# A change to a kernel

A Trainium2 kernel in Tile for eight cores. Each change is traced through the code before it is run; then its result is given, and at the end why.

## The inputs

From the reference program:

~~~python
D_MODEL = 1024
BATCH = 1
SEQ = 256
DEPTH = 1
DEC_BATCH = 1
DEC_SEQ = 4096
PAST_LEN = 512
GRID_W = 64
CHUNK = 128
ROWS_PER_CHUNK = CHUNK // GRID_W
D_MIX = D_MODEL
D_A = D_MIX // 2
D_B = D_MIX - D_A
HEAD_A = 64
H_A = D_A // HEAD_A
H_B = 8
HEAD_B = D_B // H_B
LORA_W = 64
LORA_A = 64
D_IN = 3 * D_A + D_A + 2 * LORA_W + 2 * LORA_A + 3 * D_B
NORM_EPS = 1e-6
GN_EPS = 6.4e-4
DECAY_OFFSET = 0.5
L2_EPS = 1e-12
kernel_name = 'bidir_rwkv7_chunk_gmlp_hybrid_step'
_drawn_inputs = setup_float32
def setup_float32(seed: int = 0) -> dict:
    key = jax.random.key(0)
    ks = jax.random.split(key, 32)
    f32 = jnp.float32
    nrm = lambda k, shape, s: s * jax.random.normal(k, shape, f32)
    st_shape = (DEC_BATCH, DEPTH, H_A, HEAD_A, HEAD_A)
    return {
        'x_prompt': nrm(ks[0], (BATCH, SEQ, D_MODEL), 1.0),
        'x_sample': nrm(ks[1], (DEC_BATCH, DEC_SEQ, D_MODEL), 1.0),
        'c': nrm(ks[2], (DEC_BATCH, D_MODEL), 1.0),
        'state_fwd': nrm(ks[3], st_shape, 1.0),
        'state_bwd': nrm(ks[4], st_shape, 1.0),
        'c_ctx': nrm(ks[5], (D_MODEL,), 1.0),
        'ln_pre': 1.0 + nrm(ks[6], (DEPTH, D_MODEL), 0.05),
        'ln_post': 1.0 + nrm(ks[7], (DEPTH, D_MODEL), 0.05),
        'w_mod': nrm(ks[8], (DEPTH, D_MODEL, 3 * D_MODEL), 0.5 * D_MODEL ** -0.5),
        'b_mod': nrm(ks[9], (DEPTH, 3 * D_MODEL), 0.02),
        'w_in': nrm(ks[10], (DEPTH, D_MODEL, D_IN), D_MODEL ** -0.5),
        'ts_mu': 0.25 + nrm(ks[11], (DEPTH, 2, 3 * D_A), 0.1),
        'w0': nrm(ks[12], (DEPTH, 2, D_A), 0.5),
        'w_up': nrm(ks[13], (DEPTH, 2, LORA_W, D_A), 0.5 * LORA_W ** -0.5),
        'a0': nrm(ks[14], (DEPTH, 2, D_A), 0.2),
        'a_up': nrm(ks[15], (DEPTH, 2, LORA_A, D_A), 0.5 * LORA_A ** -0.5),
        'k_k': 0.85 + nrm(ks[16], (DEPTH, 2, D_A), 0.05),
        'k_a': 1.0 + nrm(ks[17], (DEPTH, 2, D_A), 0.05),
        'r_k': nrm(ks[18], (DEPTH, 2, H_A, HEAD_A), 0.1),
        'gn_w': 1.0 + nrm(ks[19], (DEPTH, D_A), 0.05),
        'gn_b': nrm(ks[20], (DEPTH, D_A), 0.02),
        'sgu_ln_g': 1.0 + nrm(ks[21], (DEPTH, D_B), 0.05),
        'sgu_ln_b': nrm(ks[22], (DEPTH, D_B), 0.02),
        'w_s': nrm(ks[23], (DEPTH, H_B, CHUNK, CHUNK), CHUNK ** -0.5),
        'b_s': 1.0 + nrm(ks[24], (DEPTH, H_B, CHUNK), 0.1),
        'w_out': nrm(ks[25], (DEPTH, D_MIX, D_MODEL), D_MIX ** -0.5),
    }
def setup_float32(seed=0):
    import zlib
    import numpy as np
    out = dict(_drawn_inputs(seed))
    spreads = {}
    factors = {'state_fwd': 8.0,
     'state_bwd': 8.0,
     'ln_post': 3.847,
     'gn_w': 7.265,
     'gn_b': 40.31,
     'sgu_ln_g': 6.514,
     'sgu_ln_b': 36.21,
     'b_s': 3.208,
     'r_k': 3.412}
    for name, (base, spread) in spreads.items():
        noise = np.random.default_rng([zlib.crc32(name.encode()), seed]).standard_normal(out[name].shape)
        drawn = base * np.exp(spread * noise) if base else spread * noise
        out[name] = __import__('jax').numpy.asarray(drawn.astype(out[name].dtype))
    for name, factor in factors.items():
        out[name] = (out[name] * factor).astype(out[name].dtype)
    return out
def setup_inputs():
    return {k: jnp.asarray(v).astype(jnp.bfloat16) for k, v in setup_float32(0).items()}
~~~

## The kernel

This version passes the check below. Parts that the changes do not touch are left out, as marked.

~~~python
import math
import numpy as np
import ml_dtypes
import concourse.bass as bass
import concourse.tile as tile
from concourse import mybir
from concourse.kernels.custom_comms.mesh import tile_mesh_allgather_device
BF = mybir.dt.bfloat16
F32 = mybir.dt.float32
ACT = mybir.ActivationFunctionType
ALU = mybir.AluOpType
EG = [list(range(8))]
L = 546
PO = 514
NC = 9
CK = 64
CDEC = math.exp(-0.5)
def input_shard_spec():
    m = ("core_a", "core_b", "hbm")
    return {"w_mod": (None, None, m), "b_mod": (None, m)}
def _consts():
    P = np.arange(128)
    t = P % 64
    cols = {}
    arrs = []
    off = 0
    def add(name, a):
        nonlocal off
        a = np.asarray(a, np.float32).reshape(128, -1)
        cols[name] = (off, a.shape[1])
        arrs.append(a)
        off += a.shape[1]
    add("ident", np.eye(128))
    c = np.arange(64)
    add("i64", (t[:, None] == c[None, :]))
    lt = (c[None, :] < t[:, None]).astype(np.float32)
    gt = (c[None, :] > t[:, None]).astype(np.float32)
    ge = (c[None, :] >= t[:, None]).astype(np.float32)
    le = (c[None, :] <= t[:, None]).astype(np.float32)
    top = (P < 64)[:, None]
    def vari(a, b):
        return [a, b, np.where(top, a, b)]
    def dbl(a):
        return np.concatenate([a, a], 1)
    add("mN", np.concatenate([dbl(x) for x in vari(-lt, -gt)], 1))
    add("mNT", np.concatenate([dbl(x) for x in vari(-gt, -lt)], 1))
    add("mQ", np.concatenate([dbl(x) for x in vari(ge, le)], 1))
    add("mK", np.concatenate([dbl(x) for x in (-lt, -lt, -gt, -gt, -lt, -gt)], 1))
    blk64 = (P[:, None] // 64 == P[None, :] // 64)
    add("tri", np.concatenate([blk64 & (P[:, None] <= P[None, :]), blk64 & (P[:, None] >= P[None, :])], 1))
    cnt = np.zeros((128, 2, 544))
    tt = np.arange(544)
    cnt[0, 0] = tt % 64 + 1
    cnt[0, 1] = np.where(tt < 512, 64 - tt % 64, 32 - tt % 32)
    add("cnt", cnt)
    add("ones", np.ones((128, 128)))
    blk = (P[:, None] // 64 == P[None, :] // 64).astype(np.float32)
    add("blk", blk)
    add("cen", np.eye(128) - blk / 64)
    sk = np.zeros((128, 8, 16))
    for d in range(2):
        for j in range(4):
            for e in range(2):
                sk[64 * e:64 * e + 64, d * 4 + j, d * 8 + 2 * j + e] = 1
    add("selk", sk)
    sg = np.zeros((128, 4, 8))
    for m in range(4):
        for f in range(2):
            sg[64 * f:64 * f + 64, m, 2 * m + f] = 1 / 64
    add("selg", sg)
    skT = np.zeros((128, 1024))
    for r in range(16):
        skT[r, 64 * r:64 * r + 64] = 1
    add("selkT", skT)
    sgT = np.zeros((128, 512))
    for r in range(8):
        sgT[r, 64 * r:64 * r + 64] = 1
    add("selgT", sgT)
    return np.concatenate(arrs, 1).astype(ml_dtypes.bfloat16), cols
def _flags():
    f = np.ones((8, 4), np.float32)
    f[0, 0] = 0
    f[7, 1] = 0
    f[0, 2] = 0
    f[7, 3] = 0
    return f.astype(ml_dtypes.bfloat16)
def kernel(tc, ins, outs):
    nc = tc.nc
    PE, V, S, G = nc.tensor, nc.vector, nc.scalar, nc.gpsimd
    load = {"a": 0.0, "v": 0.0}
    def ncols(ap):
        n = 1
        for s in ap.shape[1:]:
            n *= s
        return n
    def evac(out, in_, eng=None):
        n = ncols(in_)
        ca, cv = 190 + 0.83 * n, 70 + 1.04 * n
        if eng is None:
            eng = "a" if load["a"] + ca <= load["v"] + cv else "v"
        if eng == "a":
            load["a"] += ca
            return S.copy(out, in_)
        load["v"] += cv
        return V.tensor_copy(out, in_)
    def act(out, in_, func, **kw):
        load["a"] += 200 + 0.83 * ncols(in_)
        return S.activation(out, in_, func, **kw)
    def tt(out, a, b, op=ALU.mult, eng=None, psum=False):
        if eng is G:
            return G.tensor_tensor(out, a, b, op=op)
        load["v"] += 70 + (1.04 if psum else 0.55) * ncols(out)
        return V.tensor_tensor(out, a, b, op=op)
    def mm(out, lhsT, rhs, start=True, stop=True):
        return PE.matmul(out, lhsT, rhs, start=start, stop=stop, skip_group_check=True)
    NOS = mybir.DependencyInfo(mybir.DependencyClass.NoSync, mybir.DependencyReason.DATA)
    def sep(prev):
        w = PE.ldweights(ident[:])
        for p in prev:
            tc.add_manual_dep(w.ins, p.ins.name, NOS, reason="row tiles share a bank")
        return w
    def after(insts, w):
        for p in insts:
            tc.add_manual_dep(p.ins, w.ins.name, NOS, reason="row tiles share a bank")
    xs, xp = ins["x_sample"], ins["x_prompt"]
    w_in, w_out = ins["w_in"], ins["w_out"]
    out_p, out_s, out_f, out_b = outs
    pid = nc.partition_id()
    carr, ccol = _consts()
    ctab = nc.inline_tensor(carr, name="ctab")
    ftab = nc.inline_tensor(_flags(), name="ftab")
    from contextlib import ExitStack
    top = ExitStack()
    pers = top.enter_context(tc.sbuf_pool(name="pers", bufs=1))
    ps = top.enter_context(tc.psum_pool(name="ps", bufs=1))
    def mmt(name="mm"):
        return ps.tile([128, 1024], F32, tag="mm", bufs=4, name=name)
    cst = pers.tile([128, carr.shape[1]], BF, name="cst")
    nc.sync.dma_start(cst[:], ctab[:, :])
    def C(name):
        o, n = ccol[name]
        return cst[:, o:o + n]
    class _I:
        def __getitem__(self, k):
            return C("ident")[k] if k != slice(None) else C("ident")
    ident = _I()
    idn = C("ident")
    i64 = C("i64")
    flg = pers.tile([128, 4], BF, name="flg")
    nc.sync.dma_start(flg[:], ftab[bass.ds(pid, 1), :].to_broadcast([128, 4]))
    epsn = pers.tile([128, 4], F32, name="epsn")
    V.memset(epsn[:, 0:1], 1e-6)
    V.memset(epsn[:, 1:2], 6.4e-4)
    V.memset(epsn[:, 2:3], 1e-12)
    V.memset(epsn[:, 3:4], 4e-6)
    p1 = ExitStack()
    wp = p1.enter_context(tc.sbuf_pool(name="wp", bufs=1))
    hT = wp.tile([128, 8, 548], BF, name="hT")
    eps_ = ExitStack()
    ep = eps_.enter_context(tc.sbuf_pool(name="ep", bufs=1))
    prow = ep.tile([128, 128], BF, name="prow")
    V.memset(prow[:], 0.0)
    R = {}
    nrow = 0
    def ld(name, ap, n):
        nonlocal nrow
        R[name] = nrow
        nc.scalar.dma_start(prow[nrow:nrow + n, :], ap)
        nrow += n
    ld("c", ins["c"].rearrange("o (r p) -> (o r) p", p=128), 8)
    ld("cc", ins["c_ctx"].rearrange("(r p) -> r p", p=128), 8)
    ld("bmod", ins["b_mod"].rearrange("o (r p) -> (o r) p", p=128), 3)
    ld("lnpre", ins["ln_pre"].rearrange("o (r p) -> (o r) p", p=128), 8)
    ld("lnpost", ins["ln_post"].rearrange("o (r p) -> (o r) p", p=128), 8)
    ld("a0", ins["a0"].rearrange("o d (r p) -> (o d r) p", p=128), 8)
    ld("kk", ins["k_k"].rearrange("o d (r p) -> (o d r) p", p=128), 8)
    ld("ka", ins["k_a"].rearrange("o d (r p) -> (o d r) p", p=128), 8)
    ld("rk", ins["r_k"].rearrange("o d (r e) p -> (o d r) (e p)", e=2), 8)
    ld("lng", ins["sgu_ln_g"].rearrange("o (r p) -> (o r) p", p=128), 4)
    for d in range(2):
        ld("mu%d" % d, ins["ts_mu"][:, d, 0:1024].rearrange("o (r p) -> (o r) p", p=128), 8)
    for d in range(2):
        ld("muv%d" % d, ins["ts_mu"][:, d, 1024:1536].rearrange("o (r p) -> (o r) p", p=128), 4)
    ld("gnb", ins["gn_b"].rearrange("o (r p) -> (o r) p", p=128), 4)
    pps = mmt("pps")
    ppsb = pps[:].bitcast(BF)
    PE.transpose(ppsb[:, 0:128], prow[:], idn)
    prm = pers.tile([128, 128], F32, name="prm")
    V.tensor_copy(prm[:], ppsb[:, 0:128])
    def pr(name, i, n=1):
        return prm[:, R[name] + i:R[name] + i + n]
    wm = ep.tile([128, 8, 384], BF, name="wm")
    nc.sync.dma_start(wm[:], ins["w_mod"][0].rearrange("(k p) n -> p k n", p=128))
    thc = ep.tile([128, 16], F32, name="thc")
    S.activation(thc[:], pr("c", 0, 16), ACT.Tanh, scale=0.5)
    sc = ep.tile([128, 8, 2], BF, name="sc")
    V.scalar_tensor_tensor(sc[:].rearrange("p k w -> p w k"), thc[:].rearrange("p (w k) -> p w k", w=2), 1.0,
                           pr("c", 0, 16).rearrange("p (w k) -> p w k", w=2), op0=ALU.add, op1=ALU.mult)
    mps = mmt("mps")
    for j in range(3):
        for k in range(8):
            mm(mps[:, 2 * j:2 * j + 2], wm[:, k, 128 * j:128 * j + 128], sc[:, k, :], start=(k == 0), stop=(k == 7))
    mmine = pers.tile([128, 6], F32, name="mmine")
    for j in range(3):
        V.tensor_scalar(mmine[:, 2 * j:2 * j + 2], mps[:, 2 * j:2 * j + 2], 0.5, pr("bmod", j), op0=ALU.mult, op1=ALU.add)
    mall = pers.tile([128, 8, 6], F32, name="mall")
    tile_mesh_allgather_device(tc, mall[:], mmine[:], "R p f -> S p R f", replica_groups=EG)
    mv = mall[:].rearrange("p r (j w) -> p w (r j)", j=3)
    shift = pers.tile([128, 2, 8], F32, name="shift")
    V.tensor_copy(shift[:], mv[:, :, 0:8])
    asc = pers.tile([128, 2, 8], F32, name="asc")
    V.scalar_tensor_tensor(asc[:], mv[:, :, 8:16], 1.0, pr("lnpre", 0, 8).unsqueeze(1).to_broadcast([128, 2, 8]),
                           op0=ALU.add, op1=ALU.mult)
    gp = pers.tile([128, 2, 8], F32, name="gp")
    tt(gp[:], mv[:, :, 16:24], pr("lnpost", 0, 8).unsqueeze(1).to_broadcast([128, 2, 8]))
    xt = [ep.tile([128, 1024], BF, name="xt%d" % i) for i in range(5)]
    for i in range(4):
        nc.sync.dma_start(xt[i][:], xs[0, bass.ds(pid * 512 + 128 * i, 128), :])
    V.memset(xt[4][:], 0.0)
    nc.sync.dma_start(xt[4][0:32, :], xp[0, bass.ds(pid * 32, 32), :])
    nc.sync.dma_start(xt[4][32:33, :], xp[0, bass.ds((pid * 32 + 255) % 256, 1), :])
    nc.sync.dma_start(xt[4][33:34, :], xp[0, bass.ds((pid * 32 + 32) % 256, 1), :])
    nc.sync.dma_start(xt[4][34:35, :], xs[0, bass.ds((pid * 512 + 4095) % 4096, 1), :])
    nc.sync.dma_start(xt[4][35:36, :], xs[0, bass.ds((pid * 512 + 512) % 4096, 1), :])
    ssq = ep.tile([128, 8], F32, name="ssq")
    xn = []
    for i in range(5):
        junk = ep.tile([128, 1024], BF, tag="junk", bufs=2, name="junk")
        S.activation(junk[:], xt[i][:], ACT.Square, accum_out=ssq[:, i:i + 1])
    rsx = ep.tile([128, 8], F32, name="rsx")
    S.activation(rsx[:, 0:5], ssq[:, 0:5], ACT.Sqrt, scale=1.0 / 1024, bias=epsn[:, 0:1])
    V.reciprocal(rsx[:, 0:5], rsx[:, 0:5])
    for i in range(5):
        t = ep.tile([128, 1024], BF, tag="xn%d" % i, name="xn")
        V.tensor_scalar(t[:], xt[i][:], rsx[:, i:i + 1], None, op0=ALU.mult)
        xn.append(t)
    for k in range(8):
        tp = mmt("tp")
# ... lines 239 to 251 left out
    def wload(name, c0, n):
        t = wp.tile([128, 8, 512], BF, tag="win", bufs=3, name="win")
        nc.sync.dma_start(t[:, :, 0:n], w_in[0, :, c0:c0 + n].rearrange("(k p) n -> p k n", p=128))
        wpieces[name] = t
    def proj(wfn):
        pt = mmt("pj")
        for k in range(8):
            mm(pt[:, 0:512], wfn(k), hT[:, k, 0:512], start=(k == 0), stop=(k == 7))
            mm(pt[:, 512:548], wfn(k), hT[:, k, 512:548], start=(k == 0), stop=(k == 7))
        return pt
    def c1(name, j):
        return lambda k: wpieces[name][:, k, 128 * j:128 * j + 128]
    mu = [[None] * 12 for _ in range(3)]
    muc = wp.tile([128, 3, 12], F32, name="muc")
# ... lines 266 to 270 left out
    def mkdg(base):
        dg = wp.tile([128, 12, 128], BF, tag="dg", bufs=2, name="dg")
        for i in range(12):
            a, b = i % 3, base + i // 3
            G.tensor_scalar(dg[:, i, :], idn, muc[:, a, b:b + 1], 0.0, op0=ALU.mult, op1=ALU.add)
        return dg
    act_p = ExitStack()
    rkvp = act_p.enter_context(tc.sbuf_pool(name="rkvp", bufs=1))
    rT = rkvp.tile([128, 4, L], BF, name="rT")
    kT = rkvp.tile([128, 4, L], BF, name="kT")
    vT = pers.tile([128, 4, L], BF, name="vT")
    def shifted(dst, dg, j, wfn):
        pt = proj(wfn)
        pre = wp.tile([128, 548], BF, tag="pre", bufs=2, name="pre")
        evac(pre[:], pt[:, 0:548])
        st = mmt("st")
        for a, o in ((2, 1), (0, 0), (1, 2)):
            mm(st[:, 0:512], dg[:, 3 * j + a, :], pre[:, o:o + 512], start=(a == 2), stop=(a == 1))
            mm(st[:, 512:546], dg[:, 3 * j + a, :], pre[:, o + 512:o + 546], start=(a == 2), stop=(a == 1))
        evac(dst[:, j, :], st[:, 0:L])
# ... lines 291 to 297 left out
    wup = wp.tile([128, 2, 512], BF, name="wup")
    aup = wp.tile([128, 2, 512], BF, name="aup")
    w0r = wp.tile([128, 2, 512], BF, name="w0r")
# ... lines 301 to 307 left out
    twd = wp.tile([128, L], BF, name="twd")
    act(twd[:], pt[:, 1:547], ACT.Tanh)
    pt = proj(c1("lo", 1))
    adT = wp.tile([128, L], BF, name="adT")
    evac(adT[:], pt[:, 1:547])
    tok = [(128 * i, 128) for i in range(4)] + [(PO, 32)]
    dgr = mkdg(0)
    for j in range(4):
# ... lines 316 to 323 left out
    dps = ExitStack()
    dp = dps.enter_context(tc.sbuf_pool(name="dp", bufs=1))
    sqk = dp.tile([128, 4, L], BF, tag="tha", name="sqk")
    tt(sqk[:], kT[:], kT[:])
    kkp = wp.tile([128, 8], F32, name="kkp")
    V.tensor_tensor(kkp[:], pr("kk", 0, 8), pr("kk", 0, 8), op=ALU.mult)
    k2s = wp.tile([128, 8, 16], BF, name="k2s")
    tt(k2s[:], C("selk").rearrange("p (a b) -> p a b", a=8), kkp[:].unsqueeze(2).to_broadcast([128, 8, 16]))
    kkrow = wp.tile([16, 1024], BF, name="kkrow")
    nc.scalar.dma_start(kkrow[:], ins["k_k"].rearrange("o d n -> o (d n)").to_broadcast([16, 1024]))
    sTk = wp.tile([16, 1024], BF, name="sTk")
# ... lines 335 to 339 left out
    rs16 = wp.tile([16, L], F32, name="rs16")
    act(rs16[:], pt[0:16, 0:L], ACT.Sqrt, bias=epsn[0:16, 2:3])
    V.reciprocal(rs16[:], rs16[:])
    rs16b = wp.tile([16, L], BF, name="rs16b")
    V.tensor_copy(rs16b[:], rs16[:])
    KR = pers.tile([128, 2, 4, 2, 576], BF, name="KR")
    BK = pers.tile([128, 2, 4, 2, 576], BF, name="BK")
    for t in (KR, BK):
        G.memset(t[:, :, :, :, 544:576], 0.0)
    GC = pers.tile([128, 2, 4, NC], F32, name="GC")
    rkd = rkvp.tile([128, 2, 4, L], BF, name="rkd")
    kac = wp.tile([128, 2, 8], F32, name="kac")
    V.tensor_scalar(kac[:, 0, :], pr("ka", 0, 8), 0.5, None, op0=ALU.mult)
    V.tensor_scalar(kac[:, 1, :], pr("ka", 0, 8), -0.5, 1.0, op0=ALU.mult, op1=ALU.add)
    a0h = wp.tile([128, 8], F32, name="a0h")
    V.tensor_scalar(a0h[:], pr("a0", 0, 8), 0.5, None, op0=ALU.mult)
    def s16(ap):
        return ap.rearrange("p j (c t) -> p j c t", t=64)
    for d in range(2):
        tha = dp.tile([128, 4, L], BF, tag="tha", name="tha")
        fk = dp.tile([128, 4, L], BF, tag="fk", name="fk")
        kk = dp.tile([128, 4, L], BF, tag="kk", name="kk")
        E = dp.tile([128, 4, NC, 65], BF, tag="E", name="E")
        ei = dp.tile([128, 4, 544], BF, tag="ei", name="ei")
        th = dp.tile([128, 5, 512], BF, tag="th", name="th")
        for i, (t0, n) in enumerate(tok):
            pt = mmt("lw")
            mm(pt[0:n, 0:512], twd[:, t0:t0 + n], wup[:, d, :], start=True, stop=False)
            mm(pt[0:n, 0:512], C("ones")[:, 0:n], w0r[:, d, :], start=False, stop=True)
            act(th[0:n, i, :], pt[0:n, 0:512], ACT.Tanh, scale=0.5)
# ... lines 370 to 413 left out
    mixT = pers.tile([128, 8, L], BF, name="mixT")
    rkb = wp.tile([128, 8, 128], BF, name="rkb")
    tt(rkb[:], C("blk").unsqueeze(1).to_broadcast([128, 8, 128]), pr("rk", 0, 8).unsqueeze(2).to_broadcast([128, 8, 128]))
    sza = pers.tile([128, 4, L], BF, name="sza")
    bon = pers.tile([128, 4, L], BF, name="bon")
    def silu2(dst, pt):
        t = wp.tile([128, L], BF, tag="tz", bufs=2, name="tz")
        act(t[:], pt[:, 1:547], ACT.Tanh, scale=0.5)
        load["v"] += 70 + 1.04 * L
        V.scalar_tensor_tensor(dst, t[:], 1.0, pt[:, 1:547], op0=ALU.add, op1=ALU.mult)
# ... lines 424 to 433 left out
    wst = wp.tile([128, 8, 128], BF, name="wst")
    wsTs = wp.tile([128, 8, 128], BF, name="wsTs")
# ... lines 436 to 441 left out
    wsp = wp.tile([32, 8, 128], BF, name="wsp")
    nc.scalar.dma_start(wsp[:], ins["w_s"][0, :, bass.ds((pid * 32) % 128, 32), :].rearrange("g p q -> p g q"))
    wsTp = wp.tile([128, 8, 32], BF, name="wsTp")
    pt = mmt("wt2")
# ... lines 446 to 449 left out
    bsr = wp.tile([128, 8, 128], BF, name="bsr")
    bsp = wp.tile([128, 8, 32], BF, name="bsp")
    G.memset(bsr[:], 0.0)
    G.memset(bsp[:], 0.0)
    nc.scalar.dma_start(bsr[0:1], ins["b_s"][:, :, :])
    nc.scalar.dma_start(bsp[0:1], ins["b_s"][:, :, bass.ds((pid * 32) % 128, 32)])
    lnb = wp.tile([128, 512], BF, name="lnb")
    nc.scalar.dma_start(lnb[:], ins["sgu_ln_b"][:, :].to_broadcast([128, 512]))
    Cs = wp.tile([128, 4, 128], BF, name="Cs")
    Cp = wp.tile([128, 4, 32], BF, name="Cp")
# ... lines 460 to 470 left out
    vn = wp.tile([128, 5, 512], BF, name="vn")
    mvs = wp.tile([128, 5, 2], F32, name="mvs")
    for i, (t0, n) in enumerate([(1 + 128 * i, 128) for i in range(4)] + [(515, 32)]):
        pt = mmt("vb")
        for k in range(8):
            mm(pt[0:n, 0:512], hT[:, k, t0:t0 + n], wpieces["vb"][:, k, :], start=(k == 0), stop=(k == 7))
        st6 = wp.tile([128, 6], F32, tag="st6", bufs=2, name="st6")
        V.bn_stats(st6[0:n], pt[0:n, 0:512])
        V.bn_aggr(mvs[0:n, i, :], st6[0:n])
        rs = wp.tile([128, 1], F32, tag="rs1", bufs=2, name="rs")
# ... lines 481 to 484 left out
    vmine = nc.dram_tensor("vmine", [32, 512], BF)
    vall = nc.dram_tensor("vall", [8, 32, 512], BF)
    nc.sync.dma_start(vmine[:, :], vn[0:32, 4, :])
    tile_mesh_allgather_device(tc, vall[:, :, :], vmine[:, :], replica_groups=EG)
    vnp = wp.tile([128, 512], BF, name="vnp")
    nc.sync.dma_start(vnp[:], vall[:, :, :].rearrange("r t c -> (r t) c")[bass.ds((pid // 4) * 128, 128), :])
    for ct in range(4):
        uz = wp.tile([128, L], BF, tag="uz", bufs=2, name="uz")
# ... lines 493 to 501 left out
        sg = wp.tile([128, 544], BF, tag="sg", bufs=2, name="sg")
# ... lines 503 to 510 left out
    lps = ExitStack()
    late = lps.enter_context(tc.sbuf_pool(name="late", bufs=1))
    yac = late.tile([128, 4, 544], F32, name="yac")
    RP = late.tile([128, 2, 4, 544], BF, name="RP")
    GSm = late.tile([128, 2, 2, 4, 128], BF, name="GSm")
    gps = ExitStack()
    gp_ = gps.enter_context(tc.sbuf_pool(name="gp_", bufs=1))
    mN, mNT, mQ = (C(n).rearrange("p (v n) -> p v n", v=3) for n in ("mN", "mNT", "mQ"))
    mK = C("mK").rearrange("p (v s n) -> p v s n", v=3, s=2)
    def gt(shape, tag, bufs=2):
        return gp_.tile(shape, BF, tag=tag, bufs=bufs, name=tag)
# ... lines 522 to 530 left out
    for i in range(5):
# ... lines 532 to 537 left out
        else:
            G.memset(t[:], 0.0)
            for s in range(2):
                for j in range(4):
                    mm(pt[64 * s:64 * s + 32, 128 * j:128 * j + 128], vT[:, j, PO:PO + 32], idn)
                evac(t[64 * s:64 * s + 32].rearrange("p j e n -> p (j e n)"), pt[64 * s:64 * s + 32, 0:512])
        vA.append(t)
    H2 = [slice(0, 64), slice(64, 128)]
    seen = set()
    state = [SP0[:, 0], SP0[:, 1]]
    def hgroup(tile_i, dd, P0):
        prompt = tile_i == 4
        ds = [0, 1] if prompt else [dd, dd]
        cols = [512, 512] if prompt else [128 * tile_i, 128 * tile_i + 64]
        va = vA[tile_i]
        mv_ = 2 if prompt else dd
        cs_ = [slice(c, c + 64) for c in cols]
        UN = [(f, e, jj) for e in range(2) for f in range(2) for jj in range(2)]
# ... lines 556 to 559 left out
        for j in range(4):
            f, jj = j % 2, j // 2
            for s in range(2):
                for e in range(2):
                    r, cc, d = H2[e], cs_[s], ds[s]
                    mm(vx[H2[s], e, :, f, jj, :], BK[r, d, j, 0, cc], KR[r, d, j, :, cc])
                    mm(vy[H2[s], e, 0, f, jj, :], KR[r, d, j, 0, cc], BK[r, d, j, 0, cc])
                    mm(vy[H2[s], e, 1, f, jj, :], BK[r, d, j, 1, cc], KR[r, d, j, 1, cc])
        nA = gt([128, 2, 2, 4, 64], "nA")
        qk = gt([128, 2, 2, 2, 4, 64], "qk")
        def fe(ap):
            return ap.rearrange("p e f jj n -> p f e (jj n)")
        def du(ap):
            return ap.rearrange("p f (e jj) n -> p f e (jj n)", e=2)
        def mb(m):
            return m.unsqueeze(1).unsqueeze(1).to_broadcast([128, 2, 2, 128])
# ... lines 576 to 580 left out
        def level(src, kX, kT, kXT, lev):
# ... lines 582 to 587 left out
            for p in range(2):
                if lev < 5:
                    views.append(q[p][:, 0:768].rearrange("p (k u n) -> p k u n", k=3, u=4))
                else:
                    views.append(q5[:, 512 * p:512 * p + 256].rearrange("p (u n) -> p u n", u=4).unsqueeze(1))
            first = {}
            def go(p, h, bank, out, lhsT, rhs):
                k_ = (p, h, bank)
                mm(out, lhsT, rhs, start=k_ not in first, stop=True)
                first[k_] = 1
            for h in range(2):
                for u in range(4):
                    for p in range(2):
                        P = H2[p]
                        v = views[p]
                        o = H2[h]
                        X, XT = src[P, h, kX, u, :] if kX is not None else None, src[P, h, kXT, u, :]
# ... lines 605 to 633 left out
        for j in range(4):
            f, jj = j % 2, j // 2
            for s in range(2):
                for e in range(2):
                    r, cc, d = H2[e], cs_[s], ds[s]
                    mm(va_[H2[f], e, s, jj, :], KR[r, d, j, 0, cc], BK[r, d, j, 1, cc])
        nAk = gt([128, 2, 4, 64], "nAk")
        tt(nAk[:].rearrange("p s (e jj) n -> p e s (jj n)", e=2), va_.rearrange("p e s jj n -> p e s (jj n)"),
# ... lines 642 to 657 left out
        for j in range(4):
            f, jj = j % 2, j // 2
            for s in range(2):
                mm(vc[H2[f], s, jj, :], KR[:, ds[s], j, 0, cs_[s]], idn)
        kA = gt([128, 2, 2, 128], "kA")
        evac(kA[:].rearrange("p s jj n -> p (s jj n)"), qc[:, 0:512])
# ... lines 664 to 697 left out
        else:
            rh = KR[:, dd, :, 1, cols[0]:cols[0] + 128].rearrange("p (jj f) n -> p f jj n", f=2)
            tt(Rb[:].rearrange("p f jj s n -> p f jj (s n)"), rh, vk[:, :, 0].rearrange("p f jj s n -> p f jj (s n)"), op=ALU.subtract, psum=True)
        for hh in range(2):
            r = H2[hh]
            tt(P0[r, :, :, :, r].rearrange("p f jj s n -> p f (jj s) n"),
               idn[r, r].unsqueeze(1).unsqueeze(1).to_broadcast([64, 2, 4, 64]),
               vk[r, :, 1].rearrange("p f jj s n -> p f (jj s) n"), op=ALU.subtract, psum=True)
        zA = gt([128, 2, 2, 4, 64], "zA")
        tt(zA[:].rearrange("p f k u n -> p f (k u n)"), qk[:, :, 1].rearrange("p f k u n -> p f (k u n)"),
           q2[:].rearrange("p (f n) -> p f n", f=2), op=ALU.add, psum=True)
        yield
        q = mmt("h")
        vh = q[:].rearrange("p (s x) -> p s x", s=2)[:, :, 0:256].rearrange("p s (j n) -> p s j n", j=4)
        for e in range(2):
            for j in range(4):
                f, jj = j % 2, j // 2
                for s in range(2):
                    mm(vh[H2[e], s, j, :], zA[H2[s], f, 1, 2 * e + jj, :], va[H2[s], j, e, :])
        H = gt([128, 2, 4, 64], "H")
        evac(H[:].rearrange("p s j n -> p s (j n)"), q[:].rearrange("p (s x) -> p s x", s=2)[:, :, 0:256])
        py = mmt("y")
        vyy = py[:].rearrange("p (s a j n) -> p s a j n", s=2, a=2, j=4)
        m1 = []
        for e in range(2):
            for j in range(4):
                f, jj = j % 2, j // 2
                for s in range(2):
                    m1.append(mm(vyy[H2[e], s, 0, j, :], va[H2[s], j, e, :], zA[H2[s], f, 0, 2 * e + jj, :], start=(j == 0), stop=False))
        yield
        pc = mmt("ch")
        SPg = gt([128, 2, 4, 128], "SPg%d" % dd)
        start_st = {}
        order = [0, 1] if prompt or dd == 0 else [1, 0]
        for k, s in enumerate(order):
            d = ds[s]
            pv = pc[:, 512 * k:512 * k + 512].rearrange("p (j n) -> p j n", j=4)
            cur_st = SP0[:, d] if prompt else state[d]
            m1.append(mm(pv[:, :, 0:64], idn, H[:, s], start=True, stop=False))
            for j in range(4):
                f, jj = j % 2, j // 2
                m1.append(mm(pv[:, j, :], P0[:, f, jj, s, :], cur_st[:, j, :], start=False, stop=True))
            start_st[s] = cur_st
            ch = 8 if prompt else 2 * tile_i + s
            last = (not prompt) and k == 1 and tile_i == (3 if dd == 0 else 0)
            dst = GSm[:, 1, d] if prompt else GSm[:, 0, d] if last else SPg[:, k]
            tt(dst, pv, GC[:, d, :, ch].unsqueeze(2).to_broadcast([128, 4, 128]), psum=True)
            if not prompt:
                state[d] = dst
            if k == 0:
                yield
        prev = m1
        for e in range(2):
            w = sep(prev)
            r = H2[e]
            curm = []
            for s in range(2):
                for j in range(4):
                    f, jj = j % 2, j // 2
                    for a in range(2):
                        curm.append(mm(vyy[r, s, a, j, :], start_st[s][r, j, 64 * a:64 * a + 64], Rb[r, f, jj, s, :], start=False, stop=True))
            after(curm, w)
            prev = curm
        if prompt:
            evac(yac[:, :, 512:544], vyy[:, 0, 0, :, 0:32])
            tt(yac[:, :, 512:544], yac[:, :, 512:544], vyy[:, 1, 0, :, 0:32], op=ALU.add, psum=True)
            for s in range(2):
                evac(RP[:, s, :, 512:544], vyy[:, s, 1, :, 0:32])
        else:
            ya = yac[:, :, cols[0]:cols[0] + 128].rearrange("p j (s n) -> p s j n", s=2)
            if tile_i in seen:
                tt(ya, ya, vyy[:, :, 0], op=ALU.add, psum=True)
            else:
                seen.add(tile_i)
                evac(ya, vyy[:, :, 0])
            evac(RP[:, dd, :, cols[0]:cols[0] + 128].rearrange("p j (s n) -> p s j n", s=2), vyy[:, :, 1])
        yield
    for gs in ([hgroup(4, 0, P0s[2])],) + tuple([hgroup(i, 0, P0s[0]), hgroup(3 - i, 1, P0s[1])] for i in range(4)):
        live = list(gs)
        while live:
            for g_ in list(live):
                try:
                    next(g_)
                except StopIteration:
                    live.remove(g_)
    GSx = late.tile([128, 2, 2, 4, 128], BF, name="GSx")
    gfl = GSm[:].rearrange("p a d j n -> p (a d j) n")
    gxl = GSx[:].rearrange("p a d j n -> p (a d j) n")
    V.tensor_copy(gxl[:, :, 0:64], gfl[:, :, 0:64])
    pt = mmt("pst")
    pb = pt[:].bitcast(BF)[:, 0:1024].rearrange("p (u n) -> p u n", n=64)
    prev = []
    for hh in range(2):
        r = slice(64 * hh, 64 * hh + 64)
        w = sep(prev) if hh else None
        cur = [PE.transpose(pb[r, u, :], gfl[r, u, 64:128], idn[r, r]) for u in range(16)]
        if w is not None:
            after(cur, w)
        prev = cur
    evac(gxl[:, :, 64:128], pb)
    gps.close()
    xps = ExitStack()
    xpp = xps.enter_context(tc.sbuf_pool(name="xpp", bufs=1))
    wo = xpp.tile([128, 8, 1024], BF, name="wo")
    nc.scalar.dma_start(wo[:], w_out[0].rearrange("(k p) n -> p k n", p=128))
    GSa = xpp.tile([128, 8, 2048], BF, name="GSa")
    tile_mesh_allgather_device(tc, GSa[:], GSx[:].rearrange("p a d j n -> p (a d j n)"), "R p f -> S p R f", replica_groups=EG)
    ga = GSa[:].rearrange("p r (a d j n) -> p r a d j n", a=2, d=2, j=4)
    hist = xpp.tile([128, 9, 2, 2, 4, 64], BF, name="hist")
    G.memset(hist[:, 0, 1], 0.0)
    s0 = xpp.tile([64, 2, 8, 64], BF, name="s0")
    for d, nm in ((0, "state_fwd"), (1, "state_bwd")):
        nc.scalar.dma_start(s0[:, d], ins[nm][0, 0].rearrange("h v k -> v h k"))
    pt = mmt("s0")
    pb = pt[:].bitcast(BF)[:, 0:512].rearrange("p (d j n) -> p d j n", d=2, j=4)
    for d in range(2):
        for j in range(4):
            PE.transpose(pb[:, d, j, :], s0[:, d, 2 * j:2 * j + 2, :].rearrange("v h k -> v (h k)"), idn[0:64, 0:64])
    V.tensor_copy(hist[:, 0, 0], pb)
    for i in range(8):
        pt = mmt("pf")
        pv = pt[:].rearrange("p (a d j n) -> p a d j n", a=2, d=2, j=4)
        prev = []
        for ph in range(2):
            w = sep(prev) if ph else None
            cur = []
            for a in range(2):
                e = (a + ph) % 2
                r = slice(64 * e, 64 * e + 64)
                for d in range(2):
                    rr = i if d == 0 else 7 - i
                    for j in range(4):
                        cur.append(mm(pv[r, a, d, j, :], ga[r, rr, a, d, j, 64:128], hist[r, i, a, d, j, :], start=True, stop=True))
            if w is not None:
                after(cur, w)
            prev = cur
        for d in range(2):
            rr = i if d == 0 else 7 - i
            tt(hist[:, i + 1, :, d], pv[:, :, d], ga[:, rr, :, d, :, 0:64], op=ALU.add, psum=True)
    pt = mmt("fs")
    pb = pt[:].bitcast(BF)[:, 0:1024].rearrange("p (d j n) -> p d j n", d=2, j=4)
    for d in range(2):
        for j in range(4):
            PE.transpose(pb[0:64, d, j, :], hist[:, 8, 1, d, j, :], idn)
    fin = xpp.tile([64, 2, 8, 64], BF, name="fin")
    V.tensor_copy(fin[:].rearrange("p d (j e) n -> p d j (e n)", e=2), pb[0:64])
    nc.scalar.dma_start(out_f[0, 0].rearrange("h v k -> v h k"), fin[:, 0])
    nc.scalar.dma_start(out_b[0, 0].rearrange("h v k -> v h k"), fin[:, 1])
    sbd = xpp.tile([128, 2, 2, 4, 128], BF, name="sbd")
    G.memset(sbd[:], 0.0)
    vpid = nc.vector.partition_id()
    for hh in range(2):
        r = slice(64 * hh, 64 * hh + 64)
        V.tensor_copy(sbd[r, 0, :, :, r], hist[r, bass.ds(vpid, 1), :, 0].rearrange("p o a j n -> p (o a) j n"))
        V.tensor_copy(sbd[r, 1, :, :, r], hist[r, bass.ds(7 - vpid, 1), :, 1].rearrange("p o a j n -> p (o a) j n"))
    y = xpp.tile([128, 4, L], BF, name="y")
    G.memset(y[:, :, 512:514], 0.0)
    for m in range(4):
        pt = mmt("yc")
        for d in range(2):
            mm(pt[:, 0:512], sbd[:, d, 0, m, :], RP[:, d, m, 0:512], start=(d == 0), stop=(d == 1))
            mm(pt[:, 512:544], sbd[:, d, 1, m, :], RP[:, d, m, 512:544], start=(d == 0), stop=(d == 1))
        tt(y[:, m, 0:512], yac[:, m, 0:512], pt[:, 0:512], op=ALU.add, psum=True)
        tt(y[:, m, PO:PO + 32], yac[:, m, 512:544], pt[:, 512:544], op=ALU.add, psum=True)
    yc = xpp.tile([128, 4, L], BF, name="yc")
    sq = xpp.tile([128, 4, L], BF, name="sq")
    vtf = mmt("vt")
    for m in range(4):
        pt = mmt("cn")
        mm(pt[:, 0:512], C("cen"), y[:, m, 0:512])
        mm(pt[:, 512:L], C("cen"), y[:, m, 512:L])
        evac(yc[:, m, :], pt[:, 0:L])
        tt(sq[:, m, :], yc[:, m, :], yc[:, m, :])
        sg_ = C("selg").rearrange("p (m n) -> p m n", m=4)[:, m, :]
        mm(vtf[0:8, 0:512], sg_, sq[:, m, 0:512], start=(m == 0), stop=(m == 3))
        mm(vtf[0:8, 512:L], sg_, sq[:, m, 512:L], start=(m == 0), stop=(m == 3))
    r8 = xpp.tile([8, L], F32, name="r8")
    S.activation(r8[:], vtf[0:8, 0:L], ACT.Sqrt, bias=epsn[0:8, 1:2])
    V.reciprocal(r8[:], r8[:])
    r8b = xpp.tile([8, L], BF, name="r8b")
    V.tensor_copy(r8b[:], r8[:])
    gnr = xpp.tile([8, 512], BF, name="gnr")
    nc.scalar.dma_start(gnr[:], ins["gn_w"][:, :].to_broadcast([8, 512]))
    sTg = xpp.tile([8, 512], BF, name="sTg")
    tt(sTg[:], C("selgT")[0:8, :], gnr[:])
    for m in range(4):
        pt = mmt("rb")
        mm(pt[:, 0:512], sTg[:, 128 * m:128 * m + 128], r8b[:, 0:512])
        mm(pt[:, 512:L], sTg[:, 128 * m:128 * m + 128], r8b[:, 512:L])
        tt(yc[:, m, :], yc[:, m, :], pt[:, 0:L], psum=True)
        tt(yc[:, m, :], yc[:, m, :], sza[:, m, :])
        tt(mixT[:, m, :], yc[:, m, :], bon[:, m, :], op=ALU.add)
    gbc = xpp.tile([128, 2, 1024], BF, name="gbc")
    for w_ in range(2):
        pt = mmt("gb")
        for k in range(8):
            dgt = xpp.tile([128, 128], BF, tag="dgt", bufs=2, name="dgt")
            V.tensor_scalar(dgt[:], idn, gp[:, w_, k:k + 1], None, op0=ALU.mult)
            mm(pt[:, 128 * k:128 * k + 128], C("ones"), dgt[:])
        evac(gbc[:, w_], pt[:])
    omine = nc.dram_tensor("omine", [544, 1024], BF)
    oall = nc.dram_tensor("oall", [8, 544, 1024], BF)
    for i, (t0, n) in enumerate(tok):
        w_ = 0 if i < 4 else 1
        pt = mmt("op")
        for kt in range(8):
            for hh in range(2):
                mm(pt[0:n, 512 * hh:512 * hh + 512], mixT[:, kt, t0:t0 + n], wo[:, kt, 512 * hh:512 * hh + 512], start=(kt == 0), stop=(kt == 7))
        junk = xpp.tile([128, 1024], BF, tag="junk", bufs=2, name="junk")
        rr = xpp.tile([128, 1], F32, tag="rr", bufs=2, name="rr")
        S.activation(junk[0:n], pt[0:n, :], ACT.Square, accum_out=rr[0:n])
        S.activation(rr[0:n], rr[0:n], ACT.Sqrt, scale=1.0 / 1024, bias=epsn[0:n, 3:4])
        V.reciprocal(rr[0:n], rr[0:n])
        ot = xpp.tile([128, 1024], BF, tag="ot", bufs=2, name="ot")
        V.scalar_tensor_tensor(ot[0:n], pt[0:n, :], rr[0:n], gbc[0:n, w_], op0=ALU.mult, op1=ALU.mult)
        xr = xpp.tile([128, 1024], BF, tag="xr", bufs=2, name="xr")
        nc.sync.dma_start(xr[0:n, :], xs[0, bass.ds(pid * 512 + t0, n), :] if i < 4 else xp[0, bass.ds(pid * 32, 32), :])
        tt(ot[0:n], ot[0:n], xr[0:n, :], op=ALU.add)
        nc.sync.dma_start(omine[128 * i:128 * i + n, :], ot[0:n])
    tile_mesh_allgather_device(tc, oall[:, :, :], omine[:, :], replica_groups=EG)
    for r in range(8):
        nc.sync.dma_start(out_s[0, 512 * r:512 * r + 512, :], oall[r, 0:512, :])
        nc.scalar.dma_start(out_p[0, 32 * r:32 * r + 32, :], oall[r, 512:544, :])
    xps.close()
    lps.close()
    top.close()
~~~

## The check

Each version is built for the chip and then run in the instruction-level simulator with its race detector on. The run must end, and the outputs must be finite and agree with the reference within bounds. A version can fail by a data race, a semaphore race, a deadlock, NaN or inf, wrong values, a read of memory that it has not written, or a refusal by the build. The simulator fills memory that was never written with NaN and refuses most reads of bytes that still belong to an earlier tile. Tile gives a tile its slot at its first write; tiles of one tag take their slots in the order in which the code first writes them, while other ready work may be reordered; a deadlock over slots is found when the kernel is built. The race detector takes semaphore waits and drains, with what follows from them, as order. Queue order serves between TensorE's matmuls and transposes, except in the row-tile case below; on another engine it does not order a compute instruction's write after an earlier compute instruction's read, whatever the distance. It also counts as data races, when nothing orders them, two engines on one PSUM bank and 32-partition quadrant, reads included; two matmuls from different row tiles of one tiling mode into one bank and quadrant; and two Pool instructions in which different Q7 cores both read or both write the same 16 partitions, the cores being counted from each operand's start partition. A wait on an engine's compute instruction covers its earlier compute instructions. Most reads of SBUF or PSUM bytes last written under another tensor's name are refused, padding included.

## Change 1, to the kernel above

~~~diff
--- before.py
+++ after.py
@@ -5,6 +5,7 @@
 import concourse.tile as tile
 from concourse import mybir
 from concourse.kernels.custom_comms.mesh import tile_mesh_allgather_device
+from concourse.libnrt import PhysicalAddress, get_dma_mask_from_physical, logical_to_physical_core_id
 BF = mybir.dt.bfloat16
 F32 = mybir.dt.float32
 ACT = mybir.ActivationFunctionType
@@ -895,29 +896,45 @@
             V.tensor_scalar(dgt[:], idn, gp[:, w_, k:k + 1], None, op0=ALU.mult)
             mm(pt[:, 128 * k:128 * k + 128], C("ones"), dgt[:])
         evac(gbc[:, w_], pt[:])
-    omine = nc.dram_tensor("omine", [544, 1024], BF)
-    oall = nc.dram_tensor("oall", [8, 544, 1024], BF)
+    land = [nc.dram_tensor("land%d" % i, [8, n, 1024], BF) for i, (t0, n) in enumerate(tok)]
+    ots = []
     for i, (t0, n) in enumerate(tok):
         w_ = 0 if i < 4 else 1
         pt = mmt("op")
         for kt in range(8):
             for hh in range(2):
                 mm(pt[0:n, 512 * hh:512 * hh + 512], mixT[:, kt, t0:t0 + n], wo[:, kt, 512 * hh:512 * hh + 512], start=(kt == 0), stop=(kt == 7))
+        xr = xpp.tile([128, 1024], BF, tag="xr%d" % i, name="xr")
+        nc.sync.dma_start(xr[0:n, :], xs[0, bass.ds(pid * 512 + t0, n), :] if i < 4 else xp[0, bass.ds(pid * 32, 32), :])
         junk = xpp.tile([128, 1024], BF, tag="junk", bufs=2, name="junk")
         rr = xpp.tile([128, 1], F32, tag="rr", bufs=2, name="rr")
         S.activation(junk[0:n], pt[0:n, :], ACT.Square, accum_out=rr[0:n])
         S.activation(rr[0:n], rr[0:n], ACT.Sqrt, scale=1.0 / 1024, bias=epsn[0:n, 3:4])
         V.reciprocal(rr[0:n], rr[0:n])
-        ot = xpp.tile([128, 1024], BF, tag="ot", bufs=2, name="ot")
+        ot = xpp.tile([128, 1024], BF, tag="ot%d" % i, name="ot")
         V.scalar_tensor_tensor(ot[0:n], pt[0:n, :], rr[0:n], gbc[0:n, w_], op0=ALU.mult, op1=ALU.mult)
-        xr = xpp.tile([128, 1024], BF, tag="xr", bufs=2, name="xr")
-        nc.sync.dma_start(xr[0:n, :], xs[0, bass.ds(pid * 512 + t0, n), :] if i < 4 else xp[0, bass.ds(pid * 32, 32), :])
         tt(ot[0:n], ot[0:n], xr[0:n, :], op=ALU.add)
-        nc.sync.dma_start(omine[128 * i:128 * i + n, :], ot[0:n])
-    tile_mesh_allgather_device(tc, oall[:, :, :], omine[:, :], replica_groups=EG)
-    for r in range(8):
-        nc.sync.dma_start(out_s[0, 512 * r:512 * r + 512, :], oall[r, 0:512, :])
-        nc.scalar.dma_start(out_p[0, 32 * r:32 * r + 32, :], oall[r, 512:544, :])
+        ots.append(ot)
+    with tc.collective(replica_groups=EG, shared_outs=[l[:, :, :] for l in land], sems=5) as cc:
+        for arm in tc.SwitchCoreId([mybir.EngineType.Pool]):
+            rank = arm.logical % 8
+            base = arm.logical - rank
+            phys = [logical_to_physical_core_id(base + r, arm.node_id_4) for r in range(8)]
+            masks = [get_dma_mask_from_physical(p, phys[0]) for p in phys]
+            pa = PhysicalAddress.from_phys(phys[0], node_id=arm.node_id_4)
+            for i, (t0, n) in enumerate(tok):
+                cc.remote_dma(land[i][rank, :, :], ots[i][0:n, :], remote_sem=cc.sems[i], pid=pa.pnc, routing_id=pa.rid,
+                              dma_engine_mask=masks[rank])
+            if rank == 0:
+                for i in range(5):
+                    cc.wait_inc(cc.sems[i], sum(m.bit_count() for m in masks), acquire=[land[i][:, :, :]])
+    for i, (t0, n) in enumerate(tok):
+        if i < 4:
+            for h in range(2):
+                (nc.sync, nc.scalar)[h].dma_start(
+                    out_s[0].rearrange("(r t) c -> r t c", r=8)[4 * h:4 * h + 4, t0:t0 + n, :], land[i][4 * h:4 * h + 4, :, :])
+        else:
+            nc.scalar.dma_start(out_p[0].rearrange("(r t) c -> r t c", r=8), land[i][:, :, :])
     xps.close()
     lps.close()
     top.close()
~~~

### Trace

1. The diff, hunk by hunk.
   - Import hunk: adds `PhysicalAddress`, `get_dma_mask_from_physical` and `logical_to_physical_core_id`.
   - `omine` and `oall` go. `land0`..`land3` are [8,128,1024] and `land4` is [8,32,1024], all in DRAM.
   - The `xr` load moves ahead of `junk`. Its tag changes from `xr` with `bufs=2` to five tags `xr0`..`xr4`, one slot each.
   - `ot` changes from one tag with two slots to five tags `ot0`..`ot4`. The five tiles are kept in `ots`.
   - The all-gather is replaced by a collective with five semaphores. Every rank sends to `phys[0]`, and only rank 0 waits.
   - The output copies read `land[i]` in place of `oall`.

2. Output loop, indices. `tok` is (0,128), (128,128), (256,128), (384,128), (514,32).
   - Trip 0 reads `mixT[:, kt, 0:128]` and `xs` rows `pid*512` to +128.
   - Trip 2 reads columns 256:384.
   - Trip 4 reads columns 514:546, has n = 32, and takes `xr` from `xp` rows `pid*32` to +32.
   - In each trip `xr[0:n]` is written before `tt(ot[0:n], ot[0:n], xr[0:n, :])` reads it, under the same tile name.
   - PSUM use is unchanged: one `mm` tile per trip, two banks. This closes.

3. Destination shapes. `land[i][rank, :, :]` is [n,1024] and `ots[i][0:n, :]` is [n,1024], both BF.
   - For trip 1, `out_s[0].rearrange("(r t) c -> r t c", r=8)` has t = 512, so `[4:8, 128:256, :]` is [4,128,1024] and matches `land[1][4:8]`.
   - For trip 4, `out_p` gives r = 8, t = 32, which matches `land[4]`.
   - The four i and two h values together cover all 4096 rows once. This closes.

4. Semaphore counts. Can the wait pass early?
   - Sender r uses `masks[r]`, and rank 0 waits on `sems[i]` for `sum(m.bit_count() for m in masks)`.
   - If each engine in a mask posts one increment, the eight senders sum to exactly that value, so no partial set meets it.
   - Each i has its own semaphore, so trip 1's increments cannot fill trip 0's count. The Trainium skill's page on DMA asks for one semaphore per in-flight slot, and this follows it.
   - Whether the helper raises one per mask bit is not printed. The count is consistent between sender and waiter.

5. Ranks 1 to 7. Who writes their `land`?
   - Every send carries `pid=pa.pnc, routing_id=pa.rid` built from `phys[0]`. For rank 3, `land[i][3]` is therefore written on rank 0's core, and nothing is written into rank 3's own `land`.
   - The wait and its `acquire` stand under `if rank == 0`.
   - The final copies stand outside that condition, so ranks 1 to 7 copy `land[i]`, which they never received, into their own `out_s` and `out_p`.
   - Unless only core 0's outputs are looked at and a DRAM copy of unwritten bytes is tolerated, this is NaN or a refused read. The printed text does not say which cores' outputs are compared, so this fault is possible, and it would be met only at run time.

6. SBUF space. Is the growth small?
   - `xr` and `ot` held 2+2 slots of 2048 bytes and now hold 5+5. The growth is 6 × 2048 = 12288 bytes per partition.
   - That is not small, and the live pools at this point are `pers`, `late` and `xpp`. It is added up in bytes, with padding to 32.

7. `pers`.
   - `cst` columns: 128 + 64 + 3×384 + 768 + 256 + 1088 + 3×128 + 128 + 32 + 1024 + 512 = 5536, so 11072 bytes.
   - `KR` and `BK`: 2·4·2·576·2 = 18432 each, 36864 together.
   - `vT` 4368, `sza` 4368, `bon` 4368, `mixT` 8736: 21840.
   - `prm` 512, `GC` 288, `mall` 192, and `shift`, `asc`, `gp` 64 each; `flg`, `epsn`, `mmine` 32 each: 1280.
   - Sum: 71056.

8. `late`: `yac` 4·544·4 = 8704, `RP` 8704, `GSm` 4096, `GSx` 4096. Sum: 25600.

9. `xpp` after the change.
   - `wo` 16384, `GSa` 8·2048·2 = 32768, `hist` 9·2·2·4·64·2 = 18432. Running sum 67584.
   - `s0` 2048, `fin` 2048, `sbd` 4096. Running sum 75776.
   - `y`, `yc`, `sq` at 4384 padded: 13152. Running sum 88928.
   - `r8` 2208, `r8b` 1120, `gnr` 1024, `sTg` 1024. Running sum 94304.
   - `gbc` 4096, `dgt` 2×256 = 512, `junk` 2×2048 = 4096, `rr` 64. Running sum 103072.
   - `xr0`..`xr4` and `ot0`..`ot4`: 20480. Sum 123552.

10. Total: 71056 + 25600 + 123552 = 220208 bytes.
    - The Trainium skill's SBUF page gives 224 KiB active less 16 KiB of DMA-descriptor scratch, about 208 KiB = 212992 bytes.
    - Before the change the same sum is 207920, which leaves 5072 bytes and agrees with a version that builds. After it the sum is 7216 bytes over.

11. Can anything lower the total?
    - `gps.close()` already stands before `xpp` opens, so `gp_` is not counted. `wp`, `rkvp` and `dp` are not counted either; their closing lines are left out, and if any were open the sum would only rise.
    - `SP0` and `P0s` are made in left-out lines and could only add.
    - Slots belong to tags. Early tiles such as `GSa` or `s0` have their own tags and do not lend room to `ot3`; `xps.close()` comes only after the output copies.
    - Removing `omine` and `oall` frees DRAM, not SBUF.
    - The one escape is a limit above 208 KiB: with the whole 224 KiB = 229376 the total would fit.

12. Source lifetime. `ots[i]` has its own slot each, so no later trip overwrites a tile still being sent. This closes, and it is the same choice that costs the space.

13. Weighing. The space overflow comes first, at the build, and holds on every schedule. Behind it stand the copies of never-received `land` on ranks 1 to 7. Index, shape and count checks close. The forecast is that the build refuses the kernel for lack of SBUF, with the unwritten `land` reads next if it does fit.

Verdict before the run: the build refuses it (chance of passing: 22 in 100).

### Result

The version was refused by the build.

~~~text
ValueError: Not enough space for pool "xpp" with 120.65625 kb per partition, max_allocated=0 in MemoryType.SB. There was 113.40625 kb per partition left
Pool allocated at kernel.py:896
~~~

## Trying a fix

Steps 9 and 10 found this. The message's 120.65625 kb is step 9's 123552 bytes for `xpp`; its 113.40625 kb left is 116128, so 7424 bytes must go. Sending only needs the final sums kept, so they go into `xr0`..`xr4`, and `ot` borrows `junk` slots.

~~~diff
--- before.py
+++ after.py
@@ -912,8 +912,8 @@
         S.activation(rr[0:n], rr[0:n], ACT.Sqrt, scale=1.0 / 1024, bias=epsn[0:n, 3:4])
         V.reciprocal(rr[0:n], rr[0:n])
-        ot = xpp.tile([128, 1024], BF, tag="ot%d" % i, name="ot")
+        ot = xpp.tile([128, 1024], BF, tag="junk", bufs=2, name="ot")
         V.scalar_tensor_tensor(ot[0:n], pt[0:n, :], rr[0:n], gbc[0:n, w_], op0=ALU.mult, op1=ALU.mult)
-        tt(ot[0:n], ot[0:n], xr[0:n, :], op=ALU.add)
-        ots.append(ot)
+        tt(xr[0:n, :], ot[0:n], xr[0:n, :], op=ALU.add)
+        ots.append(xr)
     with tc.collective(replica_groups=EG, shared_outs=[l[:, :, :] for l in land], sems=5) as cc:
         for arm in tc.SwitchCoreId([mybir.EngineType.Pool]):
~~~

Dropping five `ot` slots saves 10240 bytes, so `xpp` needs 113312 of 116128. Each sent `xr` keeps its own slot, and `junk` and `ot` take turns in two slots, each free after its last use. The sum is the same elementwise add, in place. The remaining risk is step 5: ranks 1 to 7 copy `land` bytes that they never received, which matters if the check reads those outputs or refuses such copies. Chance of passing: 76 in 100.

The patched version produced NaN or inf.

~~~text
concourse.bass_interp.WorkerFailure: Worker process crashed during simulation: 2 (exit code 1), 7 (exit code 1), 8 (exit code 1)
Worker 2 raised bass_rust.NonfiniteError: land0 has 524288 nan elements, 100%
(The other workers' errors are in this exception's `raised`, and on stderr.)
~~~

### A second try, on top of the first

The first fault is gone: the build passed, and the one it hid, step 5's, now shows. Worker 2's 524288 NaN elements of `land0` are 4·128·1024, what one copy with `[4 * h:4 * h + 4, :, :]` reads. All senders take `pid` and `routing_id` from `phys[0]`, so ranks 1 to 7 receive nothing, and `if rank == 0` gives only rank 0 a wait; yet the copies after the join run everywhere. The all-gather that the change removed filled `oall` on every rank. A repair must fill `land` on each rank and announce its count there. Gating the copies instead would leave `out_s` and `out_p` unwritten on seven cores. So each rank sends to all eight, with the mask of its pair, and counts the eight masks aimed at itself.

~~~diff
--- before.py
+++ after.py
@@ -921,12 +921,12 @@
             base = arm.logical - rank
             phys = [logical_to_physical_core_id(base + r, arm.node_id_4) for r in range(8)]
-            masks = [get_dma_mask_from_physical(p, phys[0]) for p in phys]
-            pa = PhysicalAddress.from_phys(phys[0], node_id=arm.node_id_4)
+            masks = [get_dma_mask_from_physical(p, phys[rank]) for p in phys]
             for i, (t0, n) in enumerate(tok):
-                cc.remote_dma(land[i][rank, :, :], ots[i][0:n, :], remote_sem=cc.sems[i], pid=pa.pnc, routing_id=pa.rid,
-                              dma_engine_mask=masks[rank])
-            if rank == 0:
-                for i in range(5):
-                    cc.wait_inc(cc.sems[i], sum(m.bit_count() for m in masks), acquire=[land[i][:, :, :]])
+                for q in phys:
+                    pa = PhysicalAddress.from_phys(q, node_id=arm.node_id_4)
+                    cc.remote_dma(land[i][rank, :, :], ots[i][0:n, :], remote_sem=cc.sems[i], pid=pa.pnc, routing_id=pa.rid,
+                                  dma_engine_mask=get_dma_mask_from_physical(phys[rank], q))
+            for i in range(5):
+                cc.wait_inc(cc.sems[i], sum(m.bit_count() for m in masks), acquire=[land[i][:, :, :]])
     for i, (t0, n) in enumerate(tok):
         if i < 4:
~~~

Each rank now receives eight slices per `land[i]` and announces the increments of exactly those eight sends, so its copies wait for written bytes. Arms with different totals are padded up to the largest at the join. SBUF is unchanged. The risk lies in the sends, now 40 per arm: whether the mask helper's counts hold for every pair of cores as they do for pairs ending at `phys[0]`, and whether any limit on sends is met. Chance of passing: 73 in 100.

The patched version passed the check.

The passing run confirms the patch as a whole: the pool fits and every rank's `land` is filled. It was not run on a chip. Both faults are cured, but sending to rank 0 alone is given up, and so are the `ot` tags. "A repair must fill `land` on each rank" is too strong: keeping the copies off ranks 1 to 7 would also end the NaN reads, and no printed line says which cores' outputs are compared.

## Why change 1 failed

Each tag of a pool takes its own slots, as the code sets them. Before the change two tags with `bufs=2` kept the pool at 111264 bytes, with 4864 spare. The ten tags of one slot each add 12288 bytes, 7424 more than was spare.

The second rule is the check's: memory never written holds NaN, on each core separately. A `cc.remote_dma` into a buffer that each core has separately fills only the core it is addressed to, and a wait announced in one arm supplies order, never data. Before the change the all-gather wrote every core's buffer.

On a chip. The build refuses this version, so no program exists and nothing reaches a chip.

The trace in hindsight. Steps 6 to 10 decided the first fault; step 9's sum equals the message exactly. Step 7 is false at "21840": `vT`, `sza` and `bon` pad from 4368 to 4384, giving 21888, so its sum 71056 and step 10's totals 220208 and 207920 are too low as well. Step 10 is false at "leaves 5072 bytes" (4864) and "7216 bytes over" (7424). Padding explains 48 of the 208; the other 160 are in no printed line. Step 11 rested partly on left-out lines; the refusal settles its doubt about a larger limit.

Step 5 foresaw the second fault, and the first try's run showed it as NaN once the pool fitted. Step 5's question about which cores' outputs are compared stays open, since the patched version fills them all. Step 4's doubt about one increment per mask bit is settled for the simulator: the patched version counts mask bits for every pair of cores and passed.

To carry over. When a change turns one tag with `bufs=2` into a tag per trip, multiply the added slots by the padded tile size and set that against the pool's spare bytes, padding every tile of the outer pools as well. When it replaces an all-gather by sends, list for each core who writes the buffer that this core later reads.
